# Attention value product split into rounded high and low fp32r parts, with the SBUF layout rearranged to make room

A Trainium2 kernel in raw Bass, reviewed for correctness before it was run.

## The reference

~~~python
import math
import jax, jax.numpy as jnp
from jax import lax
import numpy as np
D_MODEL = 2048
BATCH = 1
SEQ = 256
DEPTH = 1
SSM_GROUP = 16
SSM_WIDTH = D_MODEL // 2
SSM_GROUPS = SSM_WIDTH // SSM_GROUP
SSM_STATE = 64
DT_MIN = 0.001
DT_MAX = 0.1
N_HEADS = 16
QK_NOPE = 128
QK_ROPE = 64
V_HEAD = 128
Q_LORA = 512
KV_LORA = 512
ROPE_THETA = 10000.0
BLOCK_Q = 128
N_BRANCHES = 2
GATE_WIDTH = N_BRANCHES * D_MODEL
IN_WIDTH = SSM_WIDTH + Q_LORA + KV_LORA + QK_ROPE + GATE_WIDTH
D_FF = -(-8 * D_MODEL // (3 * 256)) * 256
DEEPNORM_ALPHA = (2.0 * DEPTH) ** 0.25
DEEPNORM_BETA = (8.0 * DEPTH) ** -0.25
LN_EPS = 1e-5
RMS_EPS = 1e-6
kernel_name = "hybrid_s5_mla_gated_deepnorm"
def layer_norm(x, g, b):
    x32 = x.astype(jnp.float32)
    mu = jnp.mean(x32, axis=-1, keepdims=True)
    var = jnp.mean(jnp.square(x32 - mu), axis=-1, keepdims=True)
    y = (x32 - mu) * lax.rsqrt(var + LN_EPS) * g.astype(jnp.float32) + b.astype(jnp.float32)
    return y.astype(x.dtype)
def rms_norm(x, g):
    x32 = x.astype(jnp.float32)
    y = x32 * lax.rsqrt(jnp.mean(jnp.square(x32), axis=-1, keepdims=True) + RMS_EPS)
    return (y * g.astype(jnp.float32)).astype(x.dtype)
def rope_tables(positions):
    inv_freq = 1.0 / (ROPE_THETA ** (jnp.arange(0, QK_ROPE, 2, dtype=jnp.float32) / QK_ROPE))
    ang = positions.astype(jnp.float32)[..., None] * inv_freq
    return jnp.cos(ang), jnp.sin(ang)
def apply_rope(t, cos, sin):
    t32 = t.astype(jnp.float32)
    t1, t2 = jnp.split(t32, 2, axis=-1)
    out = jnp.concatenate([t1 * cos - t2 * sin, t1 * sin + t2 * cos], axis=-1)
    return out.astype(t.dtype)
def s5_scan(u, lam_re, lam_im, log_dt, b_re, b_im, c_re, c_im, d_skip):
    f32 = jnp.float32
    bsz, seq, _ = u.shape
    u32 = u.astype(f32).reshape(bsz, seq, SSM_GROUPS, SSM_GROUP)
    lam_re = lam_re.astype(f32)
    lam_im = lam_im.astype(f32)
    dt = jnp.exp(log_dt.astype(f32))[:, None]
    mag = jnp.exp(lam_re * dt)
    ang = lam_im * dt
    abar_re = mag * jnp.cos(ang)
    abar_im = mag * jnp.sin(ang)
    den = jnp.square(lam_re) + jnp.square(lam_im)
    num_re = abar_re - 1.0
    coef_re = (num_re * lam_re + abar_im * lam_im) / den
    coef_im = (abar_im * lam_re - num_re * lam_im) / den
    b_re = b_re.astype(f32)
    b_im = b_im.astype(f32)
    bbar_re = coef_re[..., None] * b_re - coef_im[..., None] * b_im
    bbar_im = coef_re[..., None] * b_im + coef_im[..., None] * b_re
    bu_re = jnp.einsum('bsgp,gnp->bsgn', u32, bbar_re)
    bu_im = jnp.einsum('bsgp,gnp->bsgn', u32, bbar_im)
    a_re = jnp.broadcast_to(abar_re, bu_re.shape)
    a_im = jnp.broadcast_to(abar_im, bu_im.shape)
    def combine(left, right):
        ar1, ai1, br1, bi1 = left
        ar2, ai2, br2, bi2 = right
        ar = ar1 * ar2 - ai1 * ai2
        ai = ar1 * ai2 + ai1 * ar2
        br = ar2 * br1 - ai2 * bi1 + br2
        bi = ar2 * bi1 + ai2 * br1 + bi2
        return ar, ai, br, bi
    _, _, st_re, st_im = lax.associative_scan(combine, (a_re, a_im, bu_re, bu_im), axis=1)
    y = (jnp.einsum('bsgn,gpn->bsgp', st_re, c_re.astype(f32))
         - jnp.einsum('bsgn,gpn->bsgp', st_im, c_im.astype(f32))
         + d_skip.astype(f32) * u32)
    return y.reshape(bsz, seq, SSM_WIDTH).astype(u.dtype)
def mla_attention(q_nope, q_rope, k_nope, k_rope, v):
    bsz, seq = q_nope.shape[:2]
    n_blocks = seq // BLOCK_Q
    scale = 1.0 / math.sqrt(QK_NOPE + QK_ROPE)
    qn_b = q_nope.reshape(bsz, n_blocks, BLOCK_Q, N_HEADS, QK_NOPE).transpose(1, 0, 2, 3, 4)
    qr_b = q_rope.reshape(bsz, n_blocks, BLOCK_Q, N_HEADS, QK_ROPE).transpose(1, 0, 2, 3, 4)
    key_pos = jnp.arange(seq)
    def attend(args):
        blk, qn, qr = args
        s = (jnp.einsum('bqhd,bkhd->bhqk', qn, k_nope)
             + jnp.einsum('bqhr,bkr->bhqk', qr, k_rope)).astype(jnp.float32) * scale
        q_pos = blk * BLOCK_Q + jnp.arange(BLOCK_Q)
        mask = key_pos[None, :] <= q_pos[:, None]
        s = jnp.where(mask[None, None], s, -jnp.inf)
        p = jax.nn.softmax(s, axis=-1).astype(v.dtype)
        return jnp.einsum('bhqk,bkhd->bqhd', p, v)
    o = lax.map(attend, (jnp.arange(n_blocks), qn_b, qr_b))
    return o.transpose(1, 0, 2, 3, 4).reshape(bsz, seq, N_HEADS * V_HEAD)
def setup_inputs(seed: int = 0) -> dict:
    key = jax.random.key(seed)
    ks = jax.random.split(key, 26)
    f32 = jnp.float32
    L = DEPTH
    def nrm(k, shape, scale):
        return jax.random.normal(k, shape, f32) * scale
    x = jax.random.normal(ks[0], (BATCH, SEQ, D_MODEL), f32)
    offset = jax.random.randint(ks[1], (BATCH, 1), 0, 4096, dtype=jnp.int32)
    positions = offset + jnp.arange(SEQ, dtype=jnp.int32)[None, :]
    w_in = nrm(ks[2], (L, D_MODEL, IN_WIDTH), D_MODEL ** -0.5)
    ssm_lambda_re = -0.5 + nrm(ks[3], (L, SSM_GROUPS, SSM_STATE), 0.01)
    ssm_lambda_im = (math.pi * jnp.arange(SSM_STATE, dtype=f32))[None, None, :] + nrm(ks[4], (L, SSM_GROUPS, SSM_STATE), 0.01)
    ssm_log_dt = jax.random.uniform(ks[5], (L, SSM_GROUPS), f32, math.log(DT_MIN), math.log(DT_MAX))
    ssm_b_re = nrm(ks[6], (L, SSM_GROUPS, SSM_STATE, SSM_GROUP), (2.0 * SSM_GROUP) ** -0.5)
    ssm_b_im = nrm(ks[7], (L, SSM_GROUPS, SSM_STATE, SSM_GROUP), (2.0 * SSM_GROUP) ** -0.5)
    ssm_c_re = nrm(ks[8], (L, SSM_GROUPS, SSM_GROUP, SSM_STATE), (2.0 * SSM_STATE) ** -0.5)
    ssm_c_im = nrm(ks[9], (L, SSM_GROUPS, SSM_GROUP, SSM_STATE), (2.0 * SSM_STATE) ** -0.5)
    ssm_d = nrm(ks[10], (L, SSM_GROUPS, SSM_GROUP), 1.0)
    w_glu = nrm(ks[11], (L, SSM_WIDTH, 2 * D_MODEL), SSM_WIDTH ** -0.5)
    q_norm_g = 1.0 + nrm(ks[12], (L, Q_LORA), 0.02)
    w_uq = nrm(ks[13], (L, Q_LORA, N_HEADS * (QK_NOPE + QK_ROPE)), Q_LORA ** -0.5)
    kv_norm_g = 1.0 + nrm(ks[14], (L, KV_LORA), 0.02)
    w_ukv = nrm(ks[15], (L, KV_LORA, N_HEADS * (QK_NOPE + V_HEAD)), KV_LORA ** -0.5)
    w_out = nrm(ks[16], (L, D_MODEL, D_MODEL), DEEPNORM_BETA * D_MODEL ** -0.5)
    ln1_g = 1.0 + nrm(ks[17], (L, D_MODEL), 0.02)
    ln1_b = nrm(ks[18], (L, D_MODEL), 0.02)
    w_ffn_gate = nrm(ks[19], (L, D_MODEL, D_FF), D_MODEL ** -0.5)
    w_ffn_up = nrm(ks[20], (L, D_MODEL, D_FF), D_MODEL ** -0.5)
    w_ffn_down = nrm(ks[21], (L, D_FF, D_MODEL), DEEPNORM_BETA * D_FF ** -0.5)
    ln2_g = 1.0 + nrm(ks[22], (L, D_MODEL), 0.02)
    ln2_b = nrm(ks[23], (L, D_MODEL), 0.02)
    return {
        "x": x, "positions": positions, "w_in": w_in,
        "ssm_lambda_re": ssm_lambda_re, "ssm_lambda_im": ssm_lambda_im, "ssm_log_dt": ssm_log_dt,
        "ssm_b_re": ssm_b_re, "ssm_b_im": ssm_b_im, "ssm_c_re": ssm_c_re, "ssm_c_im": ssm_c_im,
        "ssm_d": ssm_d, "w_glu": w_glu,
        "q_norm_g": q_norm_g, "w_uq": w_uq, "kv_norm_g": kv_norm_g, "w_ukv": w_ukv,
        "w_out": w_out, "ln1_g": ln1_g, "ln1_b": ln1_b,
        "w_ffn_gate": w_ffn_gate, "w_ffn_up": w_ffn_up, "w_ffn_down": w_ffn_down,
        "ln2_g": ln2_g, "ln2_b": ln2_b,
    }
def reference(x, positions, w_in, ssm_lambda_re, ssm_lambda_im, ssm_log_dt, ssm_b_re, ssm_b_im,
              ssm_c_re, ssm_c_im, ssm_d, w_glu, q_norm_g, w_uq, kv_norm_g, w_ukv, w_out,
              ln1_g, ln1_b, w_ffn_gate, w_ffn_up, w_ffn_down, ln2_g, ln2_b):
    bsz, seq, _ = x.shape
    cos, sin = rope_tables(positions)
    cos_h, sin_h = cos[:, :, None, :], sin[:, :, None, :]
    split_at = [SSM_WIDTH, SSM_WIDTH + Q_LORA, SSM_WIDTH + Q_LORA + KV_LORA,
                SSM_WIDTH + Q_LORA + KV_LORA + QK_ROPE]
    h = x
    for l in range(DEPTH):
        z = h @ w_in[l]
        u_ssm, c_q, c_kv, k_rope_raw, gate_logits = jnp.split(z, split_at, axis=-1)
        y_ssm = s5_scan(u_ssm, ssm_lambda_re[l], ssm_lambda_im[l], ssm_log_dt[l], ssm_b_re[l],
                        ssm_b_im[l], ssm_c_re[l], ssm_c_im[l], ssm_d[l])
        glu_a, glu_b = jnp.split(jax.nn.gelu(y_ssm) @ w_glu[l], 2, axis=-1)
        ssm_out = glu_a * jax.nn.sigmoid(glu_b)
        q = (rms_norm(c_q, q_norm_g[l]) @ w_uq[l]).reshape(bsz, seq, N_HEADS, QK_NOPE + QK_ROPE)
        q_nope, q_rope = jnp.split(q, [QK_NOPE], axis=-1)
        q_rope = apply_rope(q_rope, cos_h, sin_h)
        kv = (rms_norm(c_kv, kv_norm_g[l]) @ w_ukv[l]).reshape(bsz, seq, N_HEADS, QK_NOPE + V_HEAD)
        k_nope, v = jnp.split(kv, [QK_NOPE], axis=-1)
        k_rope = apply_rope(k_rope_raw, cos, sin)
        mla_out = mla_attention(q_nope, q_rope, k_nope, k_rope, v)
        g_ssm, g_mla = jnp.split(jax.nn.sigmoid(gate_logits), 2, axis=-1)
        mix = (g_ssm * ssm_out + g_mla * mla_out) @ w_out[l]
        h = layer_norm(DEEPNORM_ALPHA * h + mix, ln1_g[l], ln1_b[l])
        ffn = (jax.nn.silu(h @ w_ffn_gate[l]) * (h @ w_ffn_up[l])) @ w_ffn_down[l]
        h = layer_norm(DEEPNORM_ALPHA * h + ffn, ln2_g[l], ln2_b[l])
    return h
_drawn_inputs = setup_inputs
def setup_inputs(seed=0):
    import zlib
    import numpy as np
    out = dict(_drawn_inputs(seed))
    spreads = {}
    factors = {'ssm_lambda_re': 64.0,
     'ssm_lambda_im': 64.0,
     'ssm_log_dt': 64.0,
     'ssm_b_re': 64.0,
     'ssm_b_im': 64.0,
     'ssm_c_re': 64.0,
     'ssm_c_im': 64.0,
     'q_norm_g': 8.0,
     'kv_norm_g': 8.0,
     'ln1_g': 2.712,
     'ln1_b': 2.727,
     'ln2_g': 7.985,
     'ln2_b': 8.155}
    for name, (base, spread) in spreads.items():
        noise = np.random.default_rng([zlib.crc32(name.encode()), seed]).standard_normal(out[name].shape)
        drawn = base * np.exp(spread * noise) if base else spread * noise
        out[name] = __import__('jax').numpy.asarray(drawn.astype(out[name].dtype))
    for name, factor in factors.items():
        out[name] = (out[name] * factor).astype(out[name].dtype)
    return out
~~~

## The kernel before

This version passed the check below.

Parts that the change does not touch are left out, as marked.

~~~python
from contextlib import ExitStack
import numpy as np
import concourse.bass as bass
from concourse import mybir
P = 128
TOK = 256
D = 2048
SSM_W, LORA, ROPE, HEADS = 1024, 512, 64, 16
GROUP, STATE = 16, 64
D_FF = 5632
ALPHA = 2.0 ** 0.25
LN_EPS, RMS_EPS = 1e-5, 1e-6
SM_SCALE = 1.0 / (192.0 ** 0.5)
KT = D // P
FT = D_FF // P
UT = SSM_W // P
CT = LORA // P
SLAB = 8 * P
RING = 4
HG = HEADS // 4
PAIRS = SSM_W // (2 * GROUP)
STEP = 4
HALF = STEP * GROUP
NC = TOK // STEP
PT = PAIRS // HG
FRONT0, FRONT_PER, FRONT_TURNS = 2, 4, 9
HEAD0 = FRONT_PER * FRONT_TURNS
HEAD_PER, HEAD_HOLE = 24, 5
GLU0 = HEAD0 + HEAD_PER * HG
GLU_PER = 4
OUT0 = GLU0 + GLU_PER * 8
OUT_PER = 8
EARLY = 4
FFN0 = OUT0 + OUT_PER * 4 - EARLY
FFN_PER, FFN_TURNS = 8, FT // 2
DOWN0 = FFN0 + FFN_PER * FFN_TURNS
DOWN_PER = 22
HEAD_REAL = HEAD_PER - 1
# ... lines 39 to 43 left out
C_ID, C_MASK, C_T, C_ONES, C_INVF, C_HALFPI, C_RMSEPS, C_LNEPS = 0, 128, 384, 640, 768, 769, 770, 771
C_N = 772
P_CG, P_D, P_G1, P_B1 = 0, 8, 16, 32
P_N = 48
FOLD_AT = 112
MAGIC = 12582912.0
TWO_PI = 6.283185
INV_2PI = 0.15915494309189535
PI_A, PI_B, PI_C = 6.28125, 1.93500518798828125e-3, 3.0199159819567e-07
NEG = -1.0e30
# ... lines 54 to 56 left out
ALU = mybir.AluOpType
ACT = mybir.ActivationFunctionType
DVE_HEAD = tuple(k for k in range(HEAD_PER) if k != HEAD_HOLE)
N_DVE = len(DVE_HEAD)
LO_HEAD = HEAD0
LO_GLU = LO_HEAD + HG * N_DVE
HEAD_TILES = 8
FREE0 = (8, 8)
GATHER_SP = 20
U_AT, Y_AT = (4, 6, 7, 8, 9), tuple(range(12, 23))
DVE_HEAD_STEPS = 62
DVE_GLU_STEPS = 2
DVE_OUT_STEPS = 2
# ... lines 70 to 83 left out
def build(nc, slabs, x, pos, consts, cols, ssm, ssm_b, ssm_c, ln_rows, out):
    with ExitStack() as ctx:
        def sem(name):
            return ctx.enter_context(nc.semaphore(name))
# ... lines 88 to 122 left out
        hT = folded_input("hT", a1, KT)
        a2 = a1 + 32800
        kmat = at("kmat", a2, [P, PT, HALF])
        tmp = at("tmp", a2, [P, 4, TOK])
        a3 = beyond(a2 + 4096, 0)
        act = at("act", a3, [P, FT, 2, TOK], F32R)
        o = a3
        mla = at("mla", o, [P, KT, TOK])
        xrow = at("xrow", o, [P, 2, D]); o += 16384
        gate = at("gate", o, [P, KT, TOK]); o += 16384
        ustage = at("ustage", a3 + 16384, [P, UT, STEP, NC])
        zT = at("zT", o, [P, 10, TOK])
        tmpB = at("tmpB", o, [P, 7, TOK])
        qT = at("qT", o, [P, 4, TOK])
        kT = at("kT", o + 4096, [P, 4, TOK]); o += 10240
        u4 = at("u4", o, [P, PAIRS, NC + 1]); o += PAIRS * (NC + 1) * 4
        d4 = at("d4", o, [P, 4, UT]); o += 128
        yb = at("yb", o, [P, UT, STEP, NC])
        wtmpB = at("wtmpB", o, [P, 4, (STEP - 1) * PT * GROUP])
        turn = at("turn", o, [P, 2, TOK])
        wb = at("wb", o, [P, PT, 2, STATE])
        power = at("power", o + 6144, [P, 2, 6, PAIRS]); o += 8192
        yT = folded_input("yT", beyond(o, FOLD_AT - 16), UT)
        ca = at("ca", o, [P, 2, PT, HALF + GROUP])
        wbase = at("wbase", o + 5120, [P, 2, PT, 2 * GROUP]); o += 8192
        bbar = at("bbar", o, [P, 2, PAIRS, GROUP]); o += 4096
        cP = at("cP", o, [P, PAIRS, 2, GROUP]); o += 4096 + 128
        prob = at("prob", o, [P, 384]); o += 1536
        probT = at("probT", o, [P, 384]); o += 1536
        ropecs = at("ropecs", o, [P, 2, TOK]); o += 2048
        sp = at("ssm_small", o, [P, 12, PAIRS]); o += 1536
        vT = at("vT", o, [P, 2, 4 * P]); o += 4096
        qr = at("qr", o, [P, 2, TOK]); o += 2048
        theta = at("theta", o, [P, PAIRS]); o += 4 * PAIRS
        assert o <= a3 + FT * 2 * TOK * 4 <= nc.sbuf_usable_end
        early = a3 + FT * TOK * 8 - 3 * EARLY * SLAB * 4
        eraw = at("eraw", early, [P, EARLY, SLAB])
        ehi = at("ehi", early + EARLY * SLAB * 4, [P, EARLY, SLAB], F32R)
        elo = at("elo", early + 2 * EARLY * SLAB * 4, [P, EARLY, SLAB], F32R)
        lnrow = at("lnrow", a1, [P, D], F32R)
        scol = at("scol", a2, [P, 2, P], F32R)
        srow = at("srow", a2 + 1024, [P, 2, P], F32R)
        rdiag = at("rdiag", a2 + 2048, [P, 2, P])
        stats1 = at("stats1", a2 + 3072, [P, 5, 6])
        bpar = at("bpar", a1, [P, 2, PAIRS, GROUP])
        bprod = at("bprod", a1 + 4096, [P, 4, PAIRS * GROUP])
        posi = at("posi", a2, [P, TOK], I32)
        ang = at("ang", a2 + 1024, [P, 3, TOK])
        squares = at("squares", half_way + 8192, [P, 8, TOK])
        sqsum = at("sqsum", a1 + 4096, [P, 2, TOK])
        rinv = at("rinv", a2, [P, 2, TOK])
        ps = ctx.enter_context(nc.psum_tensor("ps", [P, 8, 512], F32))
        GEMM, BU, YP, SC, TP, OP = 0, 2, 4, 5, 6, 7
        SCORE = (SC, YP, SC, BU + 1)
        H_BANK = (2, 3, 4, 5, 6, 7, 1, 0)
# ... lines 178 to 194 left out
        ssm_exp, ssm_phase, ssm_trig = sem("ssm_exp"), sem("ssm_phase"), sem("ssm_trig")
        rope_phase, rope_trig = sem("rope_phase"), sem("rope_trig")
        warm_ready, sq_sum = sem("warm_ready"), sem("sq_sum")
        sq_ready, ss_psum, rms_root, c_ready, c_hi, c_lo = (sem(n) for n in (
            "sq_ready", "ss_psum", "rms_root", "c_ready", "c_hi", "c_lo"))
        phase_ready, trig_ready, bu_psum, rotated, states_ready = (
            sem(n) for n in ("phase_ready", "trig_ready", "bu_psum", "rotated", "states_ready"))
        base_zero, u_zero, k_zero, in_u, in_d, in_y = (sem(n) for n in (
            "base_zero", "u_zero", "k_zero", "in_u", "in_d", "in_y"))
        last_u = sem("last_u")
        in_u_po, in_y_po = [sem(f"in_u_po{n}") for n in range(2)], sem("in_y_po")
        b_base, c_base, b_powers, c_powers, wt_psum, wb_ready, k_psum, k_ready, y_psum, y_ready = (sem(n) for n in (
            "b_base", "c_base", "b_powers", "c_powers", "wt_psum", "wb_ready", "k_psum", "k_ready", "y_psum", "y_ready"))
        qk_ready, scores, max_ready, exp_done, prob_ready, pt_psum, pt_copied = (
            sem(n) for n in ("qk_ready", "scores", "max_ready", "exp_done", "prob_ready",
                             "pt_psum", "pt_copied"))
        odd_parts = sem("odd_parts")
        o_psum, o_read, v_ready = sem("o_psum"), sem("o_read"), sem("v_ready")
        y_act, y_hi, y_lo = sem("y_act"), sem("y_hi"), sem("y_lo")
        glu_tanh, mix_sum, mix_hi, mix_lo = (sem(n) for n in (
            "glu_tanh", "mix_sum", "mix_hi", "mix_lo"))
        var_ready, root_ready, normed, h_psum, h_dve, h_act, h_hi, h_lo, h_rows = (sem(n) for n in (
            "var_ready", "root_ready", "normed", "h_psum", "h_dve", "h_act", "h_hi", "h_lo", "h_rows"))
        ffn_silu, ffn_prod, act_hi, act_lo, out_ready = (sem(n) for n in (
            "ffn_silu", "ffn_prod", "act_hi", "act_lo", "out_ready"))
        out_split, last_half = sem("out_split"), sem("last_half")
        lnrow_hi, lnrow_lo, split_done, s_ready, s_psum, s_copied, diag_ready, x_psum, out_act = (sem(n) for n in (
            "lnrow_hi", "lnrow_lo", "split_done", "s_ready", "s_psum", "s_copied", "diag_ready", "x_psum", "out_act"))
        def half_of(h):
            return slice(HALF * h, HALF * h + HALF)
        def by_parity(a):
            return a.rearrange("p (m a) k -> p m a k", a=2)
        def spread_piece(eng, b, q, g, done, m0=0, m1=UT):
            h = g ^ (q % 2)
            eng.dma_start(u4[HALF * h + GROUP * b:HALF * h + GROUP * b + GROUP, 4 * m0 + q:4 * m1:4, 1:NC + 1],
                          ustage[32 * q + GROUP * g:32 * q + GROUP * g + GROUP, m0:m1, b, :]).then_inc(done, 16)
        def gather_piece(eng, m0, m1, p, done):
# ... lines 232 to 238 left out
        def _(sy):
# ... lines 240 to 252 left out
            def load_half(n, s, h, done):
                cut = slice(h * 512, h * 512 + 512)
                sy.dma_start(raw[:, s:s + 1, cut], slabs[n:n + 1, :, cut].rearrange("a p n -> p a n")).then_inc(done, 16)
            def first_slab(n, s):
                sy.dma_start(raw[:, s:s + 1, :], slabs[n:n + 1].rearrange("a p n -> p a n")
# ... lines 258 to 415 left out
        def _(ac):
            st = Steps(ac, act_step)
            def high(i, start, per, k, hole=(), empty=0):
# ... lines 419 to 427 left out
                while (k + 1 + empty) % per in hole:
                    empty += 1
                nc.scalar.activation(whi[:, s, :], raw[:, s, :], ACT.Copy).then_inc(hi_ready, 1 + empty)
            def round_part(s, c0, c1):
                return nc.scalar.activation(whi[:, s, c0:c1], raw[:, s, c0:c1], ACT.Copy)
# ... lines 433 to 448 left out
            for k in range(8):
                ac.wait_ge(xt_psum, k + 1)
                nc.scalar.activation(xT[:, 2 * k:2 * k + 2, 0, :],
                                     ps[:, 2 + k % 6, :].rearrange("p (a t) -> p a t", a=2), ACT.Copy).then_inc(xt_hi, 1)
                if k in (1, 2, 3):
                    first_high(k - 1)
# ... lines 455 to 459 left out
            def front_copy(i, e, slot):
                ac.wait_ge(slab_used, FRONT0 + (3 + e if isinstance(i, int) and i == 0 else i * 4 + 2 * e + 2))
                nc.scalar.activation(zT[:, bass.ds(slot, 1), :], ps[:, e:e + 1, 0:TOK], ACT.Copy).then_inc(tile_free[e], 1)
            def u_copy(m):
                e = (m + 1) % 2
                ac.wait_ge(slab_used, FRONT0 + 2 * m + 20)
                nc.scalar.activation(ustage[:, m, :, :].rearrange("p j k -> p k j"),
                                     ps[:, e if m < UT - 1 else YP, 0:TOK].rearrange("p (k j) -> p k j", j=STEP), ACT.Copy
                                     ).then_inc(tile_free[e] if m < UT - 1 else last_u, 1)
            for e in range(2):
# ... lines 470 to 481 left out
            ac.wait_ge(ssm_phase, 2)
            nc.scalar.activation(sp[:, 5, :], theta[:, 0:PAIRS], ACT.Sin, scale=TWO_PI).then_inc(ssm_trig, 1)
            st(nc.scalar.activation(sp[:, 6, :], theta[:, 0:PAIRS], ACT.Abs))
            st.wait()
            nc.scalar.activation(sp[:, 6, :], sp[:, 6, :], ACT.Sin, scale=-TWO_PI,
# ... lines 487 to 519 left out
            for m in range(8):
                ac.wait_ge(c_ready, m + 1)
                nc.scalar.activation(cT[:, m, 0, :], zT[:, m, :], ACT.Copy).then_inc(c_hi, 1)
                if m == 3:
                    high(6, FRONT0, FRONT_PER, RING + 2)
# ... lines 525 to 550 left out
            def y_high(m):
                ac.wait_ge(y_act, 1 if m < UT - 2 else 2)
                ac.wait_ge(y_psum, HG)
                nc.scalar.activation(yT[:, m, 0, :].rearrange("p (k j) -> p j k", j=STEP), yb[:, m], ACT.Copy).then_inc(y_hi, 1)
            def head_turn(i, last=False):
                def hp(k):
                    high(i, HEAD0, HEAD_PER, k, (HEAD_HOLE,))
                def latent(k, to, h):
                    if h % 2 == 0:
                        ac.wait_ge(half_done, i * 6 + (k + h // 2 + 1))
                    else:
                        ac.wait_ge(slab_used, i * HEAD_PER + (HEAD0 + k + h // 2 + 1))
                    nc.scalar.activation(to[:, h, :], ps[:, h % 2, 0:TOK], ACT.Copy).then_inc(tile_free[h % 2], 1)
                def exps(h):
                    ac.wait_ge(max_ready, i * 4 + h + 1)
                    nc.scalar.activation(prob[:, 0:P], prob[:, 0:P], ACT.Exp, bias=sm[:, 2:3], scale=SM_SCALE,
                                         accum_out=sm[:, 4:5]).then_inc(exp_done, 1)
                    nc.scalar.activation(prob[:, P:384], prob[:, P:384], ACT.Exp, bias=sm[:, 3:4], scale=SM_SCALE,
                                         accum_out=sm[:, 5:6]).then_inc(exp_done, 1)
                def tanh_gate(g):
                    ac.wait_ge(slab_used, i * HEAD_PER + (HEAD0 + 10 + 2 * g))
                    if g == 4:
                        ac.wait_ge(in_u, 16 * 16)
                        ac.wait_ge(in_u_po[1], 16 * 16)
                    to = mla[:, bass.ds(i * 4 + g, 1), :] if g < 4 else gate[:, bass.ds(i * 4 + g - 4, 1), :]
                    nc.scalar.activation(to, ps[:, g % 2:g % 2 + 1, 0:TOK], ACT.Tanh, scale=0.5).then_inc(tile_free[g % 2], 1)
                def copy_pt(h):
                    ac.wait_ge(pt_psum, i * 4 + h + 1)
                    nc.scalar.activation(probT[:], ps[:, TP, 0:384], ACT.Copy).then_inc(pt_copied, 1)
                def base():
                    ac.wait_ge(y_ready, i + 1)
                    ac.wait_ge(base_zero, 1)
                    b_ = bbar[:, :, bass.ds(i * PT, PT), :]
                    nc.scalar.activation(wpad[:, :, 0:PT, HALF - GROUP:HALF], b_, ACT.Copy).then_inc(b_base, 1)
                    nc.scalar.activation(wpad[half_of(1), :, PT:PT + 1, HALF - GROUP:HALF],
                                         bbar[half_of(1), :, bass.ds(i * PT, 1), :], ACT.Copy).then_inc(b_base, 1)
                    nc.scalar.activation(wbase[:, :, :, 0:GROUP], b_, ACT.Copy).then_inc(b_base, 1)
                    nc.scalar.activation(ca[:, :, :, 0:GROUP].rearrange("p c n x -> p n c x"),
                                         cP[:, bass.ds(i * PT, PT), :, :], ACT.Copy).then_inc(c_base, 1)
                def weights_out(g):
                    ac.wait_ge(wt_psum, i * 2 + 2)
                    nc.scalar.activation(wb[:, :, g, :], ps[:, BU + g, :].rearrange("p (n s) -> p n s", n=PT), ACT.Copy
                                         ).then_inc(wb_ready, 1)
                def kernel_out():
                    ac.wait_ge(k_zero, 1)
                    ac.wait_ge(k_psum, i + 1)
                    for a in range(2):
                        for h in range(2):
                            from_ = ps[HALF * h:HALF * h + 32, (YP, SC)[a], 0:256].rearrange("p (m k) -> p m k", k=HALF)
                            for e in range(2):
                                nc.scalar.activation(by_parity(kmat[HALF * h + 32 * e:HALF * h + 32 * e + 32])[:, :, a, 32 * e:HALF],
                                                     from_[:, :, 0:HALF - 32 * e], ACT.Copy).then_inc(k_ready, 1)
                def values_out():
                    for t in range(2):
                        if t == 0:
                            ac.wait_ge(half_done, i * 6 + 6)
                        else:
                            ac.wait_ge(slab_used, i * HEAD_PER + HEAD0 + 8)
                        nc.scalar.activation(vT[:, t, :], ps[:, TP + t, :], ACT.Copy).then_inc(v_ready, 1)
                latent(0, qT, 0)
                latent(0, qT, 1)
                hp(4)
                latent(0, qT, 2)
                latent(0, qT, 3)
                base()
                latent(2, kT, 0)
                latent(2, kT, 1)
                hp(6)
                latent(2, kT, 2)
                latent(2, kT, 3)
                hp(7)
                weights_out(0)
                weights_out(1)
                kernel_out()
                hp(8)
                trig(i, 0)
                trig(i, 1)
# ... lines 628 to 654 left out
            def mix_high(kt, e):
                ac.wait_ge(mix_sum, kt + 1)
                nc.scalar.activation(mixT[:, bass.ds(kt, 1), 0, :], tmpB[:, 4 + e:5 + e, :], ACT.Copy, scale=0.5).then_inc(mix_hi, 1)
            def glu_turn(i, first):
                if not first:
# ... lines 660 to 666 left out
                gate_tanh(i, 1)
            glu_turn(0, True)
            with ac.Fori(1, 8) as i:
                glu_turn(i, False)
# ... lines 671 to 680 left out
            for k in range(RING):
                high(3, OUT0, OUT_PER, k + RING)
                ac.wait_ge(early_ready[k], 16)
                nc.scalar.activation(ehi[:, k, :], eraw[:, k, :], ACT.Copy).then_inc(early_hi, 1)
            first_root()
            norm_root(0, 1)
# ... lines 687 to 700 left out
            for k in range(KT):
                if k % 4 < 2:
                    ac.wait_ge(h_dve, k // 4 * 2 + k % 2 + 1)
                else:
                    ac.wait_ge(h_act, k // 4 * 2 + k % 2 + 1)
                nc.scalar.activation(hT[:, k, 0, :], tmp[:, k % 4, :], ACT.Copy).then_inc(h_hi, 1)
                if k % 4 < 2:
                    scale(k + 2)
            def ffn_turn(i, first):
                for e in range(2):
# ... lines 711 to 721 left out
                    ac.wait_ge(ffn_prod, i * 2 + e + 1)
                    nc.scalar.activation(act[:, bass.ds(i * 2 + e, 1), 0, :], tmp[:, 3:4, :], ACT.Copy).then_inc(act_hi, 1)
            ffn_turn(0, True)
            with ac.Fori(1, FFN_TURNS) as i:
                ffn_turn(i, False)
            ac.wait_ge(in_gb, 80)
            for k in range(4):
                high(0, DOWN0, 4, k + RING)
                half, cut = slice(64 * (k // 2), 64 * (k // 2) + 64), slice(1024 * (k % 2), 1024 * (k % 2) + 1024)
                ac.wait_ge(slab_used, DOWN0)
                nc.scalar.activation(lnrow[half, cut], gb[half, k // 2, cut], ACT.Copy).then_inc(lnrow_hi, 1)
            with ac.Fori(1, DOWN_PER - 1) as i:
                for k in range(4):
                    high(i, DOWN0, 4, k + RING)
            first_root()
            def s_copy(t, bank):
                ac.wait_ge(s_psum, t + 1)
                nc.scalar.activation(srow[:, t, :], ps[:, bank, 0:P], ACT.Copy).then_inc(s_copied, 1)
            def out_copy(t, n, bank, count):
                ac.wait_ge(x_psum, count)
                nc.scalar.activation(rows[:, t, n * 512:n * 512 + 512], ps[:, bank, :], ACT.Copy).then_inc(out_act, 1)
            norm_root(0, 3)
            s_copy(0, 7)
# ... lines 745 to 752 left out
        def _(pe):
# ... lines 754 to 831 left out
            pe.wait_ge(xt_lo, 8)
            fold_tile(0, 0, 4, xT, range(12, 16), False, True).then_inc(slab_used, 1)
            pe.wait_ge(lo_dve, FRONT0 + 4)
            fold_tile(1, 1, 0, xT, range(8, 16), False, True).then_inc(slab_used, 1)
            front_turn(1)
            with pe.Fori(2, 6) as i:
                front_turn(i)
            pe.wait_ge(in_cst, 16)
            for n in range(2):
                pe.wait_ge(sq_sum, n + 1)
                mm(ps[:, SC + n, 0:TOK], cst[:, C_ONES:C_ONES + P], sqsum[:, n, :], start=True, stop=True).then_inc(ss_psum, 1)
            with pe.Fori(6, FRONT_TURNS - 1) as i:
                front_turn(i)
# ... lines 845 to 847 left out
            for i in range(HG):
                def evicted(b, n):
                    pe.wait_ge(tile_free[b], i * HEAD_TILES + (FREE0[b] + n))
                def latent_tiles(k, n0, n_tiles, src0, extra=0):
                    head_low(i, k)
                    for b in range(n_tiles):
                        evicted(b % 2, n0 + b // 2)
                        ins = fold_tile(b % 2, k % RING, CT * b, cT, range(src0, src0 + CT), True, True)
                        if b < n_tiles - 1:
                            ins.then_inc(half_done, 1)
# ... lines 858 to 873 left out
                def kernels():
# ... lines 875 to 880 left out
                    for m in range(PT // 2):
                        for first, cols_, n_cols in ((0, 0, GROUP), (1, GROUP, 3 * GROUP)):
                            for c in range(2):
                                for a in range(2):
                                    n = 2 * m + a
                                    for g in range(2):
                                        h = g ^ a
                                        weight = wpad[half_of(g), c, n, HALF - 32:HALF] if first else wbase[half_of(g), c, n, :]
                                        ins = mm(ps[HALF * h:HALF * h + 32, (YP, SC)[a], m * HALF + cols_:m * HALF + cols_ + n_cols],
                                                 weight, ca[half_of(g), c, n, 0:n_cols], start=(c == 0), stop=(c == 1))
                    ins.then_inc(k_psum, 1)
                def b_product():
# ... lines 893 to 895 left out
                    for m in range(PT // 2):
                        for c in range(2):
                            for a, g in ((0, 0), (0, 1), (1, 0), (1, 1)):
                                h = g ^ a
                                slot = (m - (1 if a == 0 and g == 1 else 0)) % (PT // 2)
                                ins = mm(ps[half_of(g), BU + a, c * 256 + m * NC:c * 256 + (m + 1) * NC],
                                         wb[half_of(h), c * 4 + slot, g, :], u4[half_of(h), i * PT + 2 * m + a, 0:NC],
                                         start=True, stop=True)
                    ins.then_inc(bu_psum, 1)
                def kernel_part(m, a, start):
                    n = 2 * m + a
                    for h in range(2):
                        ins = mm(ps[half_of(h), (BU, YP)[a], m * NC:(m + 1) * NC], kmat[half_of(h), n, :],
                                 u4[half_of(h), i * PT + n, 1:NC + 1], start=start, stop=False)
                    return ins
# ... lines 911 to 915 left out
                def y_product():
                    pe.wait_ge(odd_parts, i + 1)
                    pe.wait_ge(states_ready, i * 2 + 2)
                    def state_part(m, a, c):
                        n = 2 * m + a
                        for g in range(2):
                            ins = mm(ps[half_of(g ^ a), (BU, YP)[a], m * NC:(m + 1) * NC], ca[half_of(g), c, n, GROUP:GROUP + HALF],
                                     prod[half_of(g), 2 * c + 1, n * NC:(n + 1) * NC], start=False,
                                     stop=(c == 1 and (a == 0 or m == PT // 2 - 1)))
                        return ins
                    for m in range(PT // 2):
                        kernel_part(m, 0, True)
                        for c in range(2):
                            state_part(m, 0, c)
# ... lines 930 to 932 left out
                def rotated_part(h, q, c0, n, start, stop):
                    return mm(ps[:, SCORE[h], c0:c0 + n], qr[half_of(h % 2), h // 2, q * P:(q + 1) * P],
                              zT[half_of(h % 2), 8 + h % 2, 0:n], start=start, stop=stop)
                def plain_part(h, q, c0, n, start, stop):
                    return mm(ps[:, SCORE[h], c0:c0 + n], qT[:, h, q * P:(q + 1) * P], kT[:, h, 0:n], start=start, stop=stop)
                def first_scores():
                    for b in range(2):
# ... lines 940 to 945 left out
                    for h in range(2):
                        for q, c0, n in score_blocks:
                            ins = plain_part(h, q, c0, n, False, q == 1)
                        ins.then_inc(scores, 1)
                def second_plain():
                    pe.wait_ge(max_ready, i * 4 + 1)
                    pe.wait_ge(rotated, i + 2)
                    for h in range(2, 4):
                        for q, c0, n in score_blocks:
                            plain_part(h, q, c0, n, q == 0, False)
                def second_rotated():
                    for q, c0, n in score_blocks:
                        for h in range(2, 4):
                            ins = rotated_part(h, q, c0, n, False, q == 1)
                            if q == 1:
                                ins.then_inc(scores, 1)
                def turn_probs(h):
                    if h == 0:
                        pe.wait_ge(v_ready, i * 2 + 1)
                    pe.wait_ge(prob_ready, i * 4 + h + 1)
                    nc.tensor.transpose(ps[:, TP, 0:P], prob[:, 0:P], ident)
                    nc.tensor.transpose(ps[:, TP, P:2 * P], prob[:, P:2 * P], ident)
                    nc.tensor.transpose(ps[:, TP, 2 * P:3 * P], prob[:, 2 * P:3 * P], ident).then_inc(pt_psum, 1)
                def values(h):
                    pe.wait_ge(pt_copied, i * 4 + h + 1)
                    if h == 0:
                        pe.wait_ge(v_ready, i * 2 + 2)
                    pe.wait_ge(o_read, i * 4 + h + 1)
                    mm(ps[:, OP, 0:TOK], vT[:, 0, h * P:(h + 1) * P], probT[:, 0:TOK], start=True, stop=False)
                    mm(ps[:, OP, P:TOK], vT[:, 1, h * P:(h + 1) * P], probT[:, TOK:384], start=False,
                       stop=True).then_inc(o_psum, 1)
                def gate_half(n):
                    g, h = n // 2, n % 2
                    if h == 0:
                        evicted(g % 2, 4 + g // 2)
                    if n == 0:
                        pe.wait_ge(rope_read, i + 1)
                    head_low(i, 8 + n)
                    ins = fold_tile(g % 2, (8 + n) % RING, 0, xT, range(8 * h, 8 * h + 8), h == 0, h == 1)
                    ins.then_inc(slab_used, 1)
                pe.wait_ge(c_lo, 8)
                latent_tiles(0, 0, 2, 0)
                latent_tiles(1, 1, 2, 0)
                latent_tiles(2, 2, 2, CT)
                latent_tiles(3, 3, 2, CT)
                latent_tiles(4, 4, 2, 0, extra=1)
                weight_turns()
                kernels()
                pe.wait_ge(o_read, i * 4 + 1)
                for h in range(2):
                    head_low(i, 6 + h)
                    for t in range(2):
                        ins = row_tile(TP + t, (6 + h) % RING, t, cT, range(CT + 2 * h, CT + 2 * h + 2), h == 0, h == 1)
                        if h == 1 and t == 0:
                            ins.then_inc(half_done, 1)
# ... lines 1001 to 1024 left out
            def glu_tile(i, e):
                late_low(i * GLU_PER + (GLU0 + e))
                fold_tile(e, e, 0, yT, range(UT), True, True).then_inc(slab_used, 1)
            pe.wait_ge(y_ready, HG + 1)
            pe.wait_ge(max_ready, HG * 4)
# ... lines 1030 to 1178 left out
        def _(ve):
            st = Steps(ve, dve_step)
            V = nc.vector
# ... lines 1182 to 1219 left out
            def s5_angle():
# ... lines 1221 to 1225 left out
                st(V.tensor_scalar(w[1], w[1], MAGIC, None, ALU.subtract)); st.wait()
                V.tensor_tensor(theta[:, 0:PAIRS], w[0], w[1], ALU.subtract).then_inc(ssm_phase, 1)
                st(V.tensor_tensor(w[2], re, re, ALU.mult))
                st(V.tensor_tensor(w[3], im, im, ALU.mult)); st.wait()
# ... lines 1230 to 1246 left out
            def s5_powers():
# ... lines 1248 to 1263 left out
                for n in (0, 4):
                    st(V.tensor_tensor(power[:, 0, n, :], t[0], t[1], ALU.subtract))
                    st(V.tensor_tensor(power[:, 1, n, :], t[2], t[3], ALU.add))
                st(V.tensor_scalar(theta[:], theta[:], float(STEP), None, ALU.mult)); st.wait()
                st(V.tensor_tensor(t[0], bR, bR, ALU.mult))
                st(V.tensor_tensor(t[1], bI, bI, ALU.mult))
                st(V.tensor_tensor(t[2], bR, bI, ALU.mult))
                st(V.tensor_scalar(t[3], theta[:], MAGIC, None, ALU.add)); st.wait()
                st(V.tensor_tensor(power[:, 0, 5, :], t[0], t[1], ALU.subtract))
                st(V.tensor_scalar(power[:, 1, 5, :], t[2], 2.0, None, ALU.mult))
# ... lines 1274 to 1352 left out
            with ve.Fori(0, HG) as i:
# ... lines 1354 to 1388 left out
                def phases():
                    ve.wait_ge(c_powers, i * 2 + 2)
                    turns = theta[:, bass.ds(i * PT, PT)].rearrange("p (n o) -> p n o", o=1).to_broadcast([P, PT, NC])
                    times = tvals[:, 0:NC].rearrange("p (o k) -> p o k", o=1).to_broadcast([P, PT, NC])
                    st(V.tensor_tensor(cosT[:], times, turns, ALU.mult)); st.wait()
# ... lines 1394 to 1412 left out
                def recur(n0, n1):
                    if n0 == 0:
                        st.wait()
                    for n in range(n0, n1):
                        a_ = sp[:, 3, bass.ds(i * PT + n, 1)].to_broadcast([P, NC])
                        part = slice(n * NC, (n + 1) * NC)
                        for c in range(2):
                            st(V.tensor_tensor_scan(prod[:, 2 * c + 1, part], a_, prod[:, 2 * c, part], 0.0, ALU.mult, ALU.add))
# ... lines 1421 to 1455 left out
                    ve.wait_ge(slab_used, i * HEAD_PER + (HEAD0 + 5))
                    st.wait()
                    same, cross = of_tiles(states[:, 0]), of_tiles(states[:, 1])
                    st(V.tensor_tensor(same, ps[:, 0:2, 0:TOK], ropecs[:], ALU.mult))
                    st(V.tensor_tensor(cross[:, 0, :], ps[:, 0, 0:TOK], sinr, ALU.mult))
                    V.tensor_tensor(cross[:, 1, :], ps[:, 1, 0:TOK], cosr, ALU.mult).then_inc(rope_read, 1)
                def rotate_sums():
                    same, cross = of_tiles(states[:, 0]), of_tiles(states[:, 1])
                    st.wait()
                    ve.wait_ge(rope_read, i + 1)
                    for h in range(4):
                        r, to = slice(32 * h, 32 * h + 32), 64 * (h % 2)
                        st(V.tensor_tensor(qr[to:to + 32, h // 2, :], same[r, 0, :], same[r, 1, :], ALU.subtract))
                        ins = V.tensor_tensor(qr[to + 32:to + 64, h // 2, :], cross[r, 0, :], cross[r, 1, :], ALU.add)
                        if h < 3:
                            st(ins)
                        else:
                            ins.then_inc(qk_ready, 1)
                def head_out(h):
                    ve.wait_ge(o_psum, i * 4 + h + 1)
                    ve.wait_ge(tile_free[h % 2], i * HEAD_TILES + (FREE0[h % 2] + 5 + h // 2))
                    g_ = mla[:, bass.ds(i * 4 + h, 1), :].rearrange("p a t -> p (a t)")
                    V.scalar_tensor_tensor(g_, g_, 1.0, ps[:, OP, 0:TOK], ALU.add, ALU.mult).then_inc(o_read, 1)
                head_low(i, 2)
                b_mult()
                b_sums()
                head_low(i, 3)
                c_mult()
                c_sums()
                head_low(i, 4)
                phases()
                head_low(i, 6)
                rotate()
                head_low(i, 7)
                rotate_sums()
                head_low(i, 8)
                head_low(i, 9)
                softmax_max(0)
                head_low(i, 10)
                turn_back()
                normalise(0)
                head_low(i, 11)
                head_low(i, 12)
                combine()
                recur(0, PT // 2)
                softmax_max(1)
                head_low(i, 13)
                head_low(i, 14)
                normalise(1)
                recur(PT // 2, PT)
                head_low(i, 15)
                head_out(0)
                turn_forward()
                head_low(i, 16)
                softmax_max(2)
                y_out()
                normalise(2)
                head_low(i, 17)
                head_out(1)
                head_low(i, 18)
                head_low(i, 19)
                softmax_max(3)
                head_low(i, 20)
                normalise(3)
                head_out(2)
                head_low(i, 21)
                head_low(i, 22)
                head_out(3)
                head_low(i, 23)
                head_low(i, 24)
                head_low(i, 25)
            st.leave(HG, DVE_HEAD_STEPS)
            for m in range(UT):
                ve.wait_ge(y_hi, m + 1)
                V.tensor_tensor(yT[:, m, 1, :].rearrange("p (k j) -> p j k", j=STEP), yb[:, m],
                                yT[:, m, 0, :].rearrange("p (k j) -> p j k", j=STEP).bitcast(F32), ALU.subtract).then_inc(y_lo, 1)
            def mix(kt, e):
                ve.wait_ge(glu_tanh, kt + 1)
                V.scalar_tensor_tensor(tmpB[:, 2, :], tmpB[:, e, :], 1.0, ps[:, 2 * e, 0:TOK], ALU.add, ALU.mult
                                       ).then_inc(glu_a_read, 1)
                ve.wait_ge(glu_a_read, kt + 1)
                st(V.scalar_tensor_tensor(tmpB[:, 3:4, :], gate[:, bass.ds(kt, 1), :], 1.0, tmpB[:, 2:3, :],
                                          ALU.add, ALU.mult)); st.wait()
                V.scalar_tensor_tensor(tmpB[:, 4 + e:5 + e, :], tmpB[:, 3:4, :], 0.5, mla[:, bass.ds(kt, 1), :],
                                       ALU.mult, ALU.add).then_inc(mix_sum, 1)
            def mix_low(kt, e):
# ... lines 1542 to 1560 left out
            st.enter(0, 1)
            glu_turn(0, True)
            st.leave(1, 1)
            with ve.Fori(1, 8) as i:
# ... lines 1565 to 1673 left out
            def h_row(c):
                cut = bass.ds(c * 256, 256)
                r_ = rows[:, :, cut]
                V.tensor_tensor(r_, r_, gb[:, 0:1, cut].to_broadcast([P, 2, 256]), ALU.mult).then_inc(h_rows, 1)
                ve.wait_ge(h_rows, c * 2 + 1)
                V.tensor_tensor(r_, r_, gb[:, 1:2, cut].to_broadcast([P, 2, 256]), ALU.add).then_inc(h_rows, 1)
            ffn_turn(0, True)
            ve.wait_ge(in_gb, 64)
# ... lines 1682 to 1798 left out
def shape_constants():
# ... lines 1800 to 1805 left out
    c[:, C_INVF] = np.tile(inv, 4)
# ... lines 1807 to 1810 left out
def kernel(**inputs):
# ... lines 1812 to 1834 left out
    for name, v in arrays.items():
        v = np.ascontiguousarray(v)
        given[name] = v
        args.append(nc.dram_tensor(name, v.shape, mybir.dt.from_np(v.dtype), kind="ExternalInput").ap())
    out = nc.dram_tensor("out", (TOK, D), F32, kind="ExternalOutput").ap()
# ... lines 1840 to 1843 left out
~~~

## The change

The product of probabilities and values for the first key block, which covers all 256 queries, moves from full fp32 matmuls to three fp32r matmuls: high·high, high·low and low·high. ScalarE writes the rounded parts `vhi` and `probT[:, 0, :]`. VectorE subtracts them from the PSUM originals to give `vlo` and `probT[:, 1, :]`. The second key block stays fp32 in `v1` and `probT1`, and `theta` and `vlo` move into gaps so that the layout still fits.

~~~diff
--- before.py
+++ after.py
@@ -146,15 +146,19 @@
         ca = at("ca", o, [P, 2, PT, HALF + GROUP])
         wbase = at("wbase", o + 5120, [P, 2, PT, 2 * GROUP]); o += 8192
         bbar = at("bbar", o, [P, 2, PAIRS, GROUP]); o += 4096
         cP = at("cP", o, [P, PAIRS, 2, GROUP]); o += 4096 + 128
+        theta = at("theta", o - 128 - 4096 - 4096 - 1024, [P, PAIRS])
+        o -= 32
+        probT = at("probT", o, [P, 4 + 2 * TOK], F32R)[:, 4:].rearrange("p (a t) -> p a t", a=2); o += 16 + 2048 + 16
         prob = at("prob", o, [P, 384]); o += 1536
-        probT = at("probT", o, [P, 384]); o += 1536
+        probT1 = at("probT1", o, [P, P]); o += 512 + 128
         ropecs = at("ropecs", o, [P, 2, TOK]); o += 2048
         sp = at("ssm_small", o, [P, 12, PAIRS]); o += 1536
-        vT = at("vT", o, [P, 2, 4 * P]); o += 4096
+        vhi = at("vhi", o, [P, 4 * P], F32R); o += 2048
+        v1 = at("v1", o, [P, 4 * P]); o += 2048
         qr = at("qr", o, [P, 2, TOK]); o += 2048
-        theta = at("theta", o, [P, PAIRS]); o += 4 * PAIRS
+        vlo = at("vlo", a2 + 2176, [P, 4 * P], F32R)
         assert o <= a3 + FT * 2 * TOK * 4 <= nc.sbuf_usable_end
         early = a3 + FT * TOK * 8 - 3 * EARLY * SLAB * 4
         eraw = at("eraw", early, [P, EARLY, SLAB])
         ehi = at("ehi", early + EARLY * SLAB * 4, [P, EARLY, SLAB], F32R)
@@ -209,8 +213,9 @@
             sem(n) for n in ("qk_ready", "scores", "max_ready", "exp_done", "prob_ready",
                              "pt_psum", "pt_copied"))
         odd_parts = sem("odd_parts")
         o_psum, o_read, v_ready = sem("o_psum"), sem("o_read"), sem("v_ready")
+        v_low, pt_low = sem("v_low"), sem("pt_low")
         y_act, y_hi, y_lo = sem("y_act"), sem("y_hi"), sem("y_lo")
         glu_tanh, mix_sum, mix_hi, mix_lo = (sem(n) for n in (
             "glu_tanh", "mix_sum", "mix_hi", "mix_lo"))
         var_ready, root_ready, normed, h_psum, h_dve, h_act, h_hi, h_lo, h_rows = (sem(n) for n in (
@@ -575,9 +580,10 @@
                     to = mla[:, bass.ds(i * 4 + g, 1), :] if g < 4 else gate[:, bass.ds(i * 4 + g - 4, 1), :]
                     nc.scalar.activation(to, ps[:, g % 2:g % 2 + 1, 0:TOK], ACT.Tanh, scale=0.5).then_inc(tile_free[g % 2], 1)
                 def copy_pt(h):
                     ac.wait_ge(pt_psum, i * 4 + h + 1)
-                    nc.scalar.activation(probT[:], ps[:, TP, 0:384], ACT.Copy).then_inc(pt_copied, 1)
+                    nc.scalar.activation(probT[:, 0, :], ps[:, TP, 0:TOK], ACT.Copy).then_inc(pt_copied, 1)
+                    nc.scalar.activation(probT1[:], ps[:, TP, TOK:384], ACT.Copy).then_inc(pt_copied, 1)
                 def base():
                     ac.wait_ge(y_ready, i + 1)
                     ac.wait_ge(base_zero, 1)
                     b_ = bbar[:, :, bass.ds(i * PT, PT), :]
@@ -605,9 +611,9 @@
                         if t == 0:
                             ac.wait_ge(half_done, i * 6 + 6)
                         else:
                             ac.wait_ge(slab_used, i * HEAD_PER + HEAD0 + 8)
-                        nc.scalar.activation(vT[:, t, :], ps[:, TP + t, :], ACT.Copy).then_inc(v_ready, 1)
+                        nc.scalar.activation((vhi, v1)[t][:], ps[:, TP + t, :], ACT.Copy).then_inc(v_ready, 1)
                 latent(0, qT, 0)
                 latent(0, qT, 1)
                 hp(4)
                 latent(0, qT, 2)
@@ -960,21 +966,24 @@
                             if q == 1:
                                 ins.then_inc(scores, 1)
                 def turn_probs(h):
                     if h == 0:
-                        pe.wait_ge(v_ready, i * 2 + 1)
+                        pe.wait_ge(v_low, i + 1)
                     pe.wait_ge(prob_ready, i * 4 + h + 1)
                     nc.tensor.transpose(ps[:, TP, 0:P], prob[:, 0:P], ident)
                     nc.tensor.transpose(ps[:, TP, P:2 * P], prob[:, P:2 * P], ident)
                     nc.tensor.transpose(ps[:, TP, 2 * P:3 * P], prob[:, 2 * P:3 * P], ident).then_inc(pt_psum, 1)
                 def values(h):
-                    pe.wait_ge(pt_copied, i * 4 + h + 1)
+                    cut = slice(h * P, h * P + P)
+                    pe.wait_ge(pt_copied, i * 8 + 2 * h + 2)
+                    pe.wait_ge(pt_low, i * 4 + h + 1)
                     if h == 0:
                         pe.wait_ge(v_ready, i * 2 + 2)
                     pe.wait_ge(o_read, i * 4 + h + 1)
-                    mm(ps[:, OP, 0:TOK], vT[:, 0, h * P:(h + 1) * P], probT[:, 0:TOK], start=True, stop=False)
-                    mm(ps[:, OP, P:TOK], vT[:, 1, h * P:(h + 1) * P], probT[:, TOK:384], start=False,
-                       stop=True).then_inc(o_psum, 1)
+                    mm(ps[:, OP, 0:TOK], vhi[:, cut], probT[:, 0, :], start=True, stop=False)
+                    mm(ps[:, OP, 0:TOK], vhi[:, cut], probT[:, 1, :], start=False, stop=False)
+                    mm(ps[:, OP, 0:TOK], vlo[:, cut], probT[:, 0, :], start=False, stop=False)
+                    mm(ps[:, OP, P:TOK], v1[:, cut], probT1[:], start=False, stop=True).then_inc(o_psum, 1)
                 def gate_half(n):
                     g, h = n // 2, n % 2
                     if h == 0:
                         evicted(g % 2, 4 + g // 2)
@@ -1470,8 +1479,15 @@
                         if h < 3:
                             st(ins)
                         else:
                             ins.then_inc(qk_ready, 1)
+                def values_low():
+                    ve.wait_ge(v_ready, i * 2 + 1)
+                    V.tensor_tensor(vlo[:], ps[:, TP, :], vhi[:].bitcast(F32), ALU.subtract).then_inc(v_low, 1)
+                def turned_low(h):
+                    ve.wait_ge(pt_copied, i * 8 + 2 * h + 1)
+                    V.tensor_tensor(probT[:, 1, :], ps[:, TP, 0:TOK], probT[:, 0, :].bitcast(F32), ALU.subtract
+                                    ).then_inc(pt_low, 1)
                 def head_out(h):
                     ve.wait_ge(o_psum, i * 4 + h + 1)
                     ve.wait_ge(tile_free[h % 2], i * HEAD_TILES + (FREE0[h % 2] + 5 + h // 2))
                     g_ = mla[:, bass.ds(i * 4 + h, 1), :].rearrange("p a t -> p (a t)")
@@ -1489,22 +1505,25 @@
                 head_low(i, 7)
                 rotate_sums()
                 head_low(i, 8)
                 head_low(i, 9)
+                values_low()
                 softmax_max(0)
                 head_low(i, 10)
                 turn_back()
                 normalise(0)
                 head_low(i, 11)
                 head_low(i, 12)
+                turned_low(0)
                 combine()
                 recur(0, PT // 2)
                 softmax_max(1)
                 head_low(i, 13)
                 head_low(i, 14)
                 normalise(1)
                 recur(PT // 2, PT)
                 head_low(i, 15)
+                turned_low(1)
                 head_out(0)
                 turn_forward()
                 head_low(i, 16)
                 softmax_max(2)
@@ -1514,13 +1533,15 @@
                 head_out(1)
                 head_low(i, 18)
                 head_low(i, 19)
                 softmax_max(3)
+                turned_low(2)
                 head_low(i, 20)
                 normalise(3)
                 head_out(2)
                 head_low(i, 21)
                 head_low(i, 22)
+                turned_low(3)
                 head_out(3)
                 head_low(i, 23)
                 head_low(i, 24)
                 head_low(i, 25)
~~~

## The check

The check is the build for the chip, then a run in the instruction-level simulator with its race detector on. The run must end, and the outputs must be finite and agree with the reference within bounds. The ways it can end:

A. it passes
B. a data race: two accesses to the same memory (SBUF, PSUM or DRAM) that nothing orders, a PSUM bank conflict among them
C. a semaphore race: a wait that different increments can meet, or an increment or clear that is not ordered with a wait and can change what the wait sees
D. deadlock or hang: instructions wait on each other for ever, whether the build finds the cycle, the simulator stops, or the run times out
E. NaN or inf turns up in an output or on the way
F. wrong values: finite, but they differ from the reference by more than the check allows
G. a read of memory that was never written or still holds another tile's data, or an access out of bounds
H. the build refuses the kernel: no space, an operand or instruction that the hardware rules do not allow, or a check of the builder such as low-precision accumulation
I. the chip stops the program with an error

## The review, before the run

**SBUF space.** Offsets are from `a3`.
- After `cP`, `o` is 76160. The new buffers end at 90112, and the asserted limit `FT * 2 * TOK * 4` is also 90112, so the fit is exact.
- `theta` sits at 66816..66944. `wbase` ends at 66816 and `bbar` starts at 67840, so the gap is free.
- `yT` later covers `theta`. `y_high` waits for `y_psum` at `HG`, which comes after the last `phases()` read.
- `probT` data starts at 76144, where the `yT` data appears to end. Only the unused lead pad overlaps.

**`vlo`.** It spans `a2 + 2176` to `a2 + 4224`. `kmat` ends at `a2 + 2048`, so the lower side is clear. The upper side depends on `a3 = beyond(a2 + 4096, 0)`, and `beyond` is not shown.
- With rounding to 256 and `a1` at 96 mod 256, `a2` is 128 mod 256 and `a3` is `a2 + 4224`, an exact fit.
- With rounding to 128, `vlo` would overwrite 32 floats of `mla`.
- The extra 128 after `probT1` also restores 256 alignment, so 256 is the likelier reading.

**Values.**
- `values_low` waits for `v_ready` at `i*2+1`, the copy of bank `TP`. ScalarE's other copy reads bank `OP`, so these two reads do not share a bank.
- `turn_probs(0)` now waits for `v_low`, so PE cannot overwrite `TP` early.
- Reuse of `vhi` and `vlo` in the next trip follows `half_done` from PE, after `values(3)`.

**Counts.**
- `pt_copied` gains 2 per head and 8 per trip. The waits `i*8+2h+1` and `i*8+2h+2` match.
- `pt_low` gains 4 per trip and `v_low` gains 1.
- Each of these semaphores has one incrementing engine. The new VectorE work does not use `st`, so `DVE_HEAD_STEPS` stays 62.

**Reuse of `probT`.** The old single buffer already needed `values(h-1)` ahead of `copy_pt(h)`. Given the PE order that implies, `values(h)` waits for both `pt_copied` and `pt_low`, which also protects `TP` and the low half.

**Numerics and dtypes.**
- Dropping low·low is the usual split, and both operands of each fp32r matmul are F32R.
- The low writes use the same bitcast and subtract form as the existing `yT` code.
- The accumulation starts over 0..255 and adds afterwards, and every operand is fully written first.

**Deadlock.** The new VectorE waits narrow the schedule.
- `turned_low(1)` comes before `head_low(i, 16)`, so `turn_probs(1)` must come before `gate_half(8)`.
- `values_low` comes before `softmax_max(0)`, so ScalarE must run `values_out` before `exps(0)`.
- Parts of the PE and ScalarE order are hidden. The value row tiles do precede `first_scores`, so the order looks workable.

**Least trusted place: bank `TP` between `copy_pt` and `turned_low`.** `copy_pt` now has two ScalarE reads of bank 6: columns 0..255 into `probT[:, 0, :]`, then columns 256..383 into `probT1`. Each increments `pt_copied`.

`turned_low(h)` waits only for `i * 8 + 2 * h + 1`, the first increment. It then reads `ps[:, TP, 0:TOK]` on VectorE. Nothing orders that read with the second ScalarE read, which is issued straight after the first. If VectorE is already waiting, the two reads run together.

The columns are disjoint, but the bank and all four quadrants are the same. The Trainium skill's page "PSUM — Partial Sum Buffer" states that two engines on one bank and quadrant collide even when both only read, and even on disjoint columns. It says to guard PSUM by bank and quadrant, not by address.

In the old code `copy_pt` had one ScalarE read of this bank, and the transposes it copies had no VectorE reader. The visible older code that reads PSUM from both engines uses separate banks or waits for the whole copy. Waiting for `i * 8 + 2 * h + 2` would close the gap. The remaining doubt is whether the race detector treats a read against a read in one bank as a conflict.

Chances: A 0.37, B 0.45, C 0.02, D 0.08, E 0.01, F 0.04, G 0.01, H 0.02, I 0.00.

Forecast: B.

## The result

The version failed with a data race.

~~~text
PsumBankConflict: PSUM bank conflict (core 0): DVE READ(ps) and the earlier Activation READ(ps) both use PSUM bank 6, partitions 0-31, and nothing orders them: the earlier instruction is Activation instruction #133 and engine DVE is only synchronized with Activation instructions through #132. Two engines may not access one 2048-byte PSUM bank within the same 32-partition quadrant at the same time, reads included and whether or not their bytes overlap (here partitions 0-127 on Activation and 0-127 on DVE): the bank is one single-ported RAM per partition and the hardware does not arbitrate. On trn2 the NEFF runs to completion and NRT reports TRAINIUM_NC_ERROR_TYPE_PSUM_COLLISION (NRT_EXEC_COMPLETED_WITH_ERR, code 1004), a colliding read can return corrupted data and a colliding Activation or DVE write is mostly dropped; measured for every pairing of a PE write, an Activation read or write and a DVE read or write in one block, clean across quadrants and across banks. Order the two with a semaphore wait, or put them on different banks. (neuron-cc's scheduler fences such pairs, in a pass concourse does not run; Tile serializes the accesses to each PSUM bank.)
Prior Instruction I-1335 : ACT Activation out=[dt.float32@probT1_97_set:[[128, 128], [1, 128]]] in=[dt.float32@ps_set+3328:[[4096, 128], [1, 128]], 0, 1, 0] func=ActivationFunctionType.Copy  update:S[pt_copied]++1
Current Instruction I-8861 : DVE TensorTensor wait:S[pt_copied]>=R[DVE_tmp_8858] out=[dt.float32r@probT_95_set+260:[[516, 128], [1, 256]]] in=[dt.float32@ps_set+3072:[[4096, 128], [1, 256]], dt.float32@probT_95_set+4:[[516, 128], [1, 256]]] op=AluOpType.subtract  update:S[pt_low]++1
~~~

## The repair

A later version passed the same check. Against the failing version:

~~~diff
--- before.py
+++ after.py
@@ -1478,19 +1478,19 @@
                         ins = V.tensor_tensor(qr[to + 32:to + 64, h // 2, :], cross[r, 0, :], cross[r, 1, :], ALU.add)
                         if h < 3:
                             st(ins)
                         else:
                             ins.then_inc(qk_ready, 1)
                 def values_low():
                     ve.wait_ge(v_ready, i * 2 + 1)
                     V.tensor_tensor(vlo[:], ps[:, TP, :], vhi[:].bitcast(F32), ALU.subtract).then_inc(v_low, 1)
                 def turned_low(h):
-                    ve.wait_ge(pt_copied, i * 8 + 2 * h + 1)
+                    ve.wait_ge(pt_copied, i * 8 + 2 * h + 2)
                     V.tensor_tensor(probT[:, 1, :], ps[:, TP, 0:TOK], probT[:, 0, :].bitcast(F32), ALU.subtract
                                     ).then_inc(pt_low, 1)
                 def head_out(h):
                     ve.wait_ge(o_psum, i * 4 + h + 1)
                     ve.wait_ge(tile_free[h % 2], i * HEAD_TILES + (FREE0[h % 2] + 5 + h // 2))
                     g_ = mla[:, bass.ds(i * 4 + h, 1), :].rearrange("p a t -> p (a t)")
                     V.scalar_tensor_tensor(g_, g_, 1.0, ps[:, OP, 0:TOK], ALU.add, ALU.mult).then_inc(o_read, 1)
                 head_low(i, 2)
                 b_mult()
~~~

## Why

**The lines.** The change splits `copy_pt` into two ScalarE reads of the same bank:

`nc.scalar.activation(probT[:, 0, :], ps[:, TP, 0:TOK], ACT.Copy).then_inc(pt_copied, 1)`

`nc.scalar.activation(probT1[:], ps[:, TP, TOK:384], ACT.Copy).then_inc(pt_copied, 1)`

It also adds a VectorE reader, `turned_low`, which waits with `ve.wait_ge(pt_copied, i * 8 + 2 * h + 1)` and then reads `ps[:, TP, 0:TOK]`.

**The counts.** Each head adds 2 to `pt_copied` and each trip adds 8. Before head `h` of trip `i` the value is `i * 8 + 2 * h`. The first copy makes it `+ 1` and the second makes it `+ 2`. A wait for `+ 1` therefore orders VectorE after the first copy only.

That is enough for the data, because `turned_low` subtracts `probT[:, 0, :]`, which the first copy writes. It is not enough for the bank. The second copy follows at once on ScalarE and still reads bank `TP`, which is 6.

**The message.** A partition of `ps` holds 8 × 512 = 4096 floats, so bank 6 starts at 3072.
- The prior instruction reads `ps_set+3328`, which is 3072 + 256, with 128 columns into `probT1`. It is the second copy.
- The current one reads `ps_set+3072` with 256 columns and updates `pt_low`. It is the subtract in `turned_low`.
- The tool says DVE is synchronized with Activation only through #132, while the second copy is #133. That is the missing step from `+ 1` to `+ 2`.

The columns 0..255 and 256..383 are disjoint, but bank and quadrants are shared. The tool counts two reads as a conflict: "reads included and whether or not their bytes overlap".

**Why the version before was clean here.** It had one ScalarE copy of 384 columns for each head. `turned_low`, the VectorE read of these transposes, is new with the change.

**The repair.** One line changes: the wait becomes `i * 8 + 2 * h + 2`. VectorE then starts its read only when both ScalarE reads of bank 6 for that head have completed. This is a cure, because it adds the ordering that was missing. VectorE gives up the chance to start during the 128-column copy. The later version passed the same check with nothing else changed.

The rest of the change has no part in the fault: the new addresses of `theta`, `vlo` and `probT`, the three fp32r matmuls, and the PE waits on `v_low` and `pt_low`. `values_low` also reads bank 6 on VectorE, but the copy ScalarE makes next in `values_out` reads `TP + 1`, bank 7.

**Not settled.** The wait value in the message is held in a register, so the message does not name the trip or head. It also shows a missing order, not how long the two reads would overlap in time.

## On a chip

Yes, it could do harm on a chip: the Trainium skill's PSUM page reports that a ScalarE read and a VectorE read overlapping on one bank and quadrant raise `PSUM_COLLISION` (status 1004) and mostly return wrong data, even on disjoint columns. Here that could corrupt `probT1` or the low half of `probT` whenever the two reads overlap. This rests on that page and the tool message; no chip run of this kernel is shown.

## The review in hindsight

The review was right. The deciding step was to count both increments of `copy_pt` against the wait in `turned_low`, and then to ask about the bank instead of the columns: "Nothing orders that read with the second ScalarE read, which is issued straight after the first." It also named the wait that the later version uses, `i * 8 + 2 * h + 2`.

One earlier line is too generous. Under "Counts" it says that the waits `i*8+2h+1` and `i*8+2h+2` "match". They match as numbers that are reached, and the first does cover the data it guards, but it does not cover the bank. The review corrects this itself further down.

It kept 0.37 on a pass, and the remaining doubt it states is whether a read against a read counts in the checker. The page it cites had already settled that such a pair collides on the chip; for this pair, the checker's coverage was still open.

## What to carry to other kernels

When one PSUM evacuation is split into several instructions that each increment the same semaphore, recheck every waiter on another engine that touches that bank. Check that it is ordered with every one of those accesses that shares its bank and quadrant, not just with the one that produced its data. Two reads on different engines that nothing orders count as a conflict on one bank and quadrant, even on disjoint columns. A new reader that subtracts a rounded copy from its PSUM original is one place to look for this.
